# A change to a kernel

A Trainium2 kernel in raw Bass. Each change is traced through the code before it is run; then its result is given, and at the end why.

## The inputs

From the reference program:

~~~python
D_MODEL = 1024
BATCH = 1
SEQ = 256
DEPTH = 2
N_EVEN = (DEPTH + 1) // 2
N_ODD = DEPTH // 2
QBLK = 128
EPS = 1e-6
MASK_VALUE = -1e30
A_WIDTH = D_MODEL // 2
A_HEAD_DIM = 64
A_HEADS = A_WIDTH // (2 * A_HEAD_DIM)
B_WIDTH = D_MODEL - A_WIDTH
POOL_WINDOWS = (2, 4, 8, 16)
B_GROUPS = len(POOL_WINDOWS)
B_GROUP_DIM = B_WIDTH // B_GROUPS
AB_IN = 3 * A_WIDTH + B_WIDTH
C_HEAD_DIM = 64
C_Q_HEADS = D_MODEL // C_HEAD_DIM
C_KV_HEADS = 2
C_GROUP = C_Q_HEADS // C_KV_HEADS
C_WINDOW = 128
C_IN = (C_Q_HEADS + 2 * C_KV_HEADS) * C_HEAD_DIM
D_FF = 2816
CONV_W = 3
DEPTH_2 = 1
CHUNK = 64
D_CONV = 512
CONV_WIDTH = 31
N_HEADS = 8
HEAD_DIM = 64
D_ATTN = N_HEADS * HEAD_DIM
D_MIX = D_CONV + D_ATTN
Q_BLOCK = 128
N_IN = 2 * D_CONV + 3 * D_ATTN + N_HEADS
_drawn_inputs = setup_inputs
def setup_inputs(seed=0):
    out = dict(first_inputs(seed))
    for name, value in second_inputs(seed + 1).items():
        if name != "x":
            out[name + "_2"] = value
    return out
def setup_inputs(seed=0):
    import zlib
    import numpy as np
    out = dict(_drawn_inputs(seed))
    spreads = {}
    factors = {'a_q_norm': 4.709,
     'a_k_norm': 6.053,
     'a_sub_norm': 4.323,
     'c_norm': 7.127,
     'c_q_norm': 8.0,
     'c_k_norm': 8.0,
     'f_norm': 3.123,
     'f_conv_b': 3.071,
     'ffn1_norm_2': 3.961,
     'conv_b_2': 3.643,
     'conv_ln_b_2': 27.436,
     'out_norm_conv_2': 18.201,
     'out_norm_attn_2': 17.165,
     'ffn2_norm_2': 5.096,
     'c_sinks': 8.0,
     'mix_norm_2': 3.588,
     'conv_ln_g_2': 5.511}
    for name, (base, spread) in spreads.items():
        noise = np.random.default_rng([zlib.crc32(name.encode()), seed]).standard_normal(out[name].shape)
        drawn = base * np.exp(spread * noise) if base else spread * noise
        out[name] = __import__('jax').numpy.asarray(drawn.astype(out[name].dtype))
    for name, factor in factors.items():
        out[name] = (out[name] * factor).astype(out[name].dtype)
    return out
~~~

## The kernel

This version passes the check below. Parts that the changes do not touch are left out, as marked.

~~~python
from contextlib import ExitStack
import numpy as np
from concourse import mybir
ALU = mybir.AluOpType
ACT = mybir.ActivationFunctionType
F32 = mybir.dt.float32
F32R = mybir.dt.float32r
P = 128
S = 256
DT = 8
FT = 22
NR = 3
NH = 4
# ... lines 14 to 53 left out
    project("w_in", (1024, 1536), (1152, 1664), (1280, 1792), (2048, 2176), (1408, 1920), (2304, 2432))
    rows("w_out", 2, 3, 0, 1)
    ffn("ffn2_w13", "ffn2_w2")
    return plan
PLAN = chunk_plan()
NCH = len(PLAN)
class Steps:
    def __init__(self, sem):
        self.sem, self.n = sem, 0
    def up(self):
        self.n += 1
        return self.sem, 1
def place(*order):
    return {e: i + 1 for i, e in enumerate(order)}
SPANS = ((0, 128, 128), (128, 384, 256))
FP = FT // 2
L0, F0, L1, F1, F2, MIX, F3 = range(7)
FFNS = {F0: 0, F1: 1, F2: 2, F3: 3}
NARROW = 2
# ... lines 73 to 78 stand in the diff
SUMS = {L0: 2, F0: 6, L1: 9, F1: 13, F2: 17, MIX: 20, F3: 24}
L0_M = place(4, 6, 0, 5, 1, 7, 2, 3)
L0_MM = place(0, 2, 1, 3)
LAST = {FIRST[ph + 1] - 1: ph for ph in (L0, F0, L1, F1, F2, MIX)}
USED = place(*[i for i in range(NCH - 1) if i not in LAST])
L0_CHUNK = {"q1": 0, "q0": 1, "q2": 2, "q3": 3, "u0": 4, "u1": 5, "v0": 6, "v1": 7}
L1_CHUNK = {"q0": 45, "q1": 46, "kv": 47, "q2": 48, "q3": 49}
MIX_CHUNK = {"a1": 120, "a2": 121, "a0": 122, "a3": 123, "fl": 124, "q0": 125, "q1": 126, "q2": 127, "v0": 128,
             "q3": 129, "v1": 130}
MIX_E = place(1, 2, 0, 3)
MIX_GLU = place(1, 2, 0, 3)
LEAD = 4
EARLY = 20
MIX_M = place(4, 5, 6, 7, 0, 1, 2, 3)
POOL_TAPS = place(*[(0, j) for j in range(31)], *[(3, j) for j in range(EARLY, 31)])
DVE_TAPS = place(*[(1, j) for j in range(LEAD)], *[t for j in range(31 - LEAD) for t in ((2, j), (1, j + LEAD))],
                 *[(2, j) for j in range(31 - LEAD, 31)])
PRODUCTS = place(*[t for t in POOL_TAPS if t[1] > 0])
def low_done(i):
    return 4 if i == 0 else i + 5
def program(nc, x, wst, par_d, cst_d, bias_a_d, bias_c_d, invcnt_d, wgroup_d, fin_d, out):
    ctx = ExitStack()
    with ctx:
        def sb(name, shape, dt=F32, where=ctx):
            return where.enter_context(nc.sbuf_tensor(name, shape, dt))
        def sem(name):
            return ctx.enter_context(nc.semaphore(name))
# ... lines 106 to 109 left out
        raw = sb("raw", [P, NR, 2048])
        whi = sb("whi", [P, NH, 2048], F32R)
        wlo = sb("wlo", [P, NH, 2048], F32R)
        gain_x = sb("gain_x", [P, DT + DT * S])
        X = gain_x[:, DT:].rearrange("p (a b) -> p a b", a=DT)
        G2 = sb("G2", [P, DT, 2, S], F32R)
        Ghi, Glo = G2[:, :, 0, :], G2[:, :, 1, :]
        cst = sb("cst", [P, NCST])
        par = sb("par", [P, NPAR])
        with ExitStack() as reg:
            bias = sb("bias", [P, 16 * S], F32, reg)
        sb("below_LR", [P, 8 * S])
        LR = sb("LR", [P, DT, S], F32R)
        R = sb("R", [P, S])
        Rt = sb("Rt", [P, S])
        rcol = sb("rcol", [P, 2])
        sq = sb("sq", [P, 2, 512])
        acc = sb("acc", [P, 512])
        eps = sb("eps", [P, 1])
        sb("off_64", [P, 8])
        with ExitStack() as reg:
            A2 = sb("A2", [P, FT, 2, S], F32R, reg)
            Ahi, Alo = A2[:, :, 0, :], A2[:, :, 1, :]
            E2 = A2[:, FT - DT:FT, :, :]
# ... lines 134 to 139 stand in the diff
            QK = sb("QK", [P, 9, S], F32, reg)
            QR = sb("QR", [P, 2, 512], F32, reg)
            Vt = sb("Vt", [P, 2, 512], F32, reg)
            Pb = sb("Pb", [P, NB, 2, 384], F32, reg)
            PT = sb("PT", [P, 2, 2, 384], F32, reg)
            UP = sb("UP", [P, 4, 288], F32, reg)
            Y = sb("Y", [P, 4, S], F32, reg)
            Ob = sb("Ob", [P, 4, S], F32, reg)
            T = sb("T", [P, 4, 288], F32, reg)
            st = sb("st", [P, NB, 32], F32, reg)
            PR = Ob
            OR = QR[:, :, :].rearrange("p a (b c) -> p (a b) c", b=2)
            lamt = sb("lamt", [P, 8], F32, reg)
            gsc = sb("gsc", [P, 4], F32, reg)
        upper = bias[:, 2048:4096].rearrange("p (a b) -> p a b", a=8)
        invcnt = upper[:, 0:4, :]
        wgroup = upper[:, 4:6, :]
        xt_ap = bias[:, 2048:4096].rearrange("p (t d) -> p t d", t=2)
        fin = bias[:, 1024:2048]
# ... lines 159 to 164 left out
        def f(ap):
            return ap.bitcast(F32)
# ... lines 167 to 174 left out
        cs = [slice(h * 512, h * 512 + 512) for h in range(2)]
# ... lines 176 to 180 left out
        s_raw = [sem(f"s_raw{i}") for i in range(NR)]
        s_out = sem("s_out")
        s_hi, s_lo, s_used = sem("s_hi"), sem("s_lo"), sem("s_used")
        s_acc, s_x, s_ghi, s_glo = sem("s_acc"), sem("s_x"), sem("s_ghi"), sem("s_glo")
        s_sq, s_sum, s_nrm, s_rt, s_R, s_Rlog = (sem(n) for n in ("s_sq", "s_sum", "s_nrm", "s_rt", "s_R", "s_Rlog"))
# ... lines 186 to 191 left out
        s_sc, s_bias, s_mx, s_exp, s_prob, s_rec, s_prob2 = (
            sem(n) for n in ("s_sc", "s_bias", "s_mx", "s_exp", "s_prob", "s_rec", "s_prob_mix"))
        s_ta, s_tb, s_pt0, s_pta, s_ptb, s_ptb2, s_pv, s_vt = (
            sem(n) for n in ("s_ta", "s_tb", "s_pt_l0", "s_pta", "s_ptb", "s_ptb_mix", "s_pv", "s_vt"))
        s_m0, s_m1, s_m2, s_mhi = sem("s_m_l0"), sem("s_m_l1"), sem("s_m_mix"), sem("s_mhi")
        s_lsum, s_lexp, s_lam, s_gsc, s_eps = sem("s_lsum"), sem("s_lexp"), sem("s_lam"), sem("s_gsc"), sem("s_eps")
        s_o, s_z, s_zln, s_zr, s_on, s_u, s_pool, s_mm, s_mmhi, s_upz = (
            sem(n) for n in ("s_o", "s_z", "s_zln", "s_zr", "s_on", "s_u", "s_pool", "s_mm", "s_mmhi", "s_upz"))
        s_k, s_kv, s_ksq, s_kb, s_kln, s_kn, s_sd, s_sink, s_o1 = (
            sem(n) for n in ("s_k", "s_kv", "s_ksq", "s_kb", "s_kln", "s_kn", "s_sd", "s_sink", "s_o1"))
        s_ga, s_sg, s_glu, s_tapp, s_tapd, s_tape, s_prod, s_up30 = (
            sem(n) for n in ("s_ga", "s_sg", "s_glu", "s_tapp", "s_tapd", "s_tape", "s_prod", "s_up30"))
        s_fz, s_fm, s_f1, s_fd, s_tz, s_cum1, s_lr0, s_cum, s_lr = (
            sem(n) for n in ("s_fz", "s_fm", "s_f1", "s_fd", "s_tz", "s_cum1", "s_lr0", "s_cum", "s_lr"))
        s_o2, s_n, s_nln, s_nr = sem("s_o2"), sem("s_n"), sem("s_nln"), sem("s_nr")
        s_xs, s_xc, s_xq, s_xln, s_xr, s_xm, s_xsi, s_xq2 = (
            sem(n) for n in ("s_xs", "s_xc", "s_xq", "s_xln", "s_xr", "s_xm", "s_xsi", "s_xq2"))
        s_on2, s_mh2 = sem("s_on2"), sem("s_mh2")
        s_xt, s_xtc, s_last, s_lsq, s_lf, s_lr2, s_sqa = (
# ... lines 211 to 216 stand in the diff
            for j in range(4):
                ws = slice(512 * j + (DT if j else 0), 512 * j + DT + 512)
                sp.dma_start(gain_x[:, ws], x[:, ws]).then_inc(s_xin[j], 16)
            sp.dma_start(cst[:, 0:128], cst_d[:, 0:128]).then_inc(s_ones, 16)
            for j in range(2):
                ws = slice(1024 * j, 1024 * j + 1024)
                sp.dma_start(raw[:, 1, ws], wst[1][:, ws]).then_inc(s_w1[j], 16)
            sp.dma_start(raw[:, 2, :], wst[2][:, :]).then_inc(s_raw[2], 16)
            sp.dma_start(cst[:, 128:NCST], cst_d[:, 128:NCST]).then_inc(s_cst, 16)
            for i in range(3, NCH):
                if i == FIRST[F0] + 9:
                    sp.wait_ge(s_nlo, 2)
                    sp.dma_start(bias[:, :], bias_c_d).then_inc(s_bc, 16)
                if i == FIRST[F1] + 5:
                    sp.wait_ge(s_glo, 8 * F1 + 8)
                    sp.dma_start(fin, fin_d).then_inc(s_fin, 16)
                sp.wait_ge(s_lo, low_done(i - NR))
                w = slice(0, widths[i])
                sp.dma_start(raw[:, i % NR, w], wst[i][:, w]).then_inc(s_raw[i % NR], 16)
                if i == 3:
                    sp.dma_start(par[:, :], par_d).then_inc(s_par, 16)
                if i == 4:
                    sp.dma_start(bias[:, 0:4 * S], bias_a_d).then_inc(s_ba, 16)
                if i == 5:
                    sp.dma_start(wgroup, two(wgroup_d)).then_inc(s_wg, 16)
                    sp.dma_start(invcnt, invcnt_d.rearrange("p (a b) -> p a b", a=4)).then_inc(s_ic, 16)
            for n, (t, h) in enumerate(((0, 0), (0, 1), (1, 0), (1, 1))):
                sp.wait_ge(s_last, n + 1)
                sp.dma_start(out[0, t * P:t * P + P, cs[h]], xt_ap[:, t, cs[h]]).then_inc(s_out, 16)
            sp.wait_ge(s_out, 64)
        @block.tensor
        def _(pe):
            def mm(o, a, b, start, stop):
                return pe.matmul(o, a, b, start=start, stop=stop, skip_group_check=True)
            def three(o, lh, ll, rh, rl, first, last):
                mm(o, lh, rh, first, False)
# ... lines 253 to 259 stand in the diff
                    pe.wait_ge(s_lo, low_done(i))
                for n in range(2):
                    for k in range(4 * h, 4 * h + 4):
                        if n == 0 and ph is not None:
                            pe.wait_ge(s_glo, 8 * ph + k + 1)
                        if n == 0 and i == 1 and k % 4 == 0:
                            pe.wait_ge(s_lo, 5 + k // 4)
                        ws = slice(n * P, n * P + P)
                        last = three(bank[b][:, n * S:n * S + S], h3[:, k, ws], l3[:, k, ws], G[:, k, 0, :], G[:, k, 1, :],
                                     k == 0 and n == 0, k == DT - 1)
                if h == 1:
                    last.then_inc(s_used, 1)
            def first_chunk(b):
                h3, l3 = weights(0, DT)
                for j in range(4):
                    for n in range(2):
                        ws = slice(n * P, n * P + P)
                        for k in (2 * j, 2 * j + 1):
                            if n == 0:
                                pe.wait_ge(s_glo, k + 1)
                                pe.wait_ge(s_lo, j + 1)
                            last = three(bank[b][:, n * S:n * S + S], h3[:, k, ws], l3[:, k, ws], Ghi[:, k, :], Glo[:, k, :],
                                         k == 0 and n == 0, k == DT - 1)
                last.then_inc(s_used, 1)
            def wide(b, i, h, ph=None, normed=None):
                h3, l3 = weights(i, DT)
                if h == 0:
                    pe.wait_ge(s_lo, low_done(i))
                for n in range(2):
                    for k in range(4 * h, 4 * h + 4):
# ... lines 290 to 293 left out
                        ws = slice(n * P, n * P + P)
                        mm(bank[b + n], h3[:, k, ws], G2[:, k, :, :].rearrange("p a s -> p (a s)"), k == 0, False)
                        last = mm(bank[b + n][:, 0:S], l3[:, k, ws], G2[:, k, 0, :], False, k == DT - 1)
                if h == 1:
                    last.then_inc(s_used, 1)
            def tokens_first(b, i):
                h3, l3 = weights(i, DT)
                pe.wait_ge(s_lo, low_done(i))
                for t in range(2):
                    for k in range(DT):
                        xs = slice(t * P, t * P + P)
                        last = three(bank[b][:, t * S:t * S + S], Ghi[:, k, xs], Glo[:, k, xs], h3[:, k, :], l3[:, k, :],
                                     k == 0, k == DT - 1)
                last.then_inc(s_used, 1)
# ... lines 308 to 324 left out
            def add_rows(ph, i, j, hi, lo, first, last, tiles_ready, frees, kt2, tokens_out=False):
                h3, l3 = weights(i, 2)
                pe.wait_ge(s_lo, low_done(i))
                halves = 1 if tokens_out else 2
                def one(kk, b, h):
                    k = 2 * j + kk
                    if tokens_out:
                        xs, ws = slice(b // 2 * P, b // 2 * P + P), slice(b % 2 * 512, b % 2 * 512 + 512)
                        return three(bank[at(ph, b)][:, :], hi[:, k, xs], lo[:, k, xs], h3[:, kk, ws], l3[:, kk, ws],
                                     first and kk == 0, last and kk == 1)
                    ws = slice((2 * b + h) * P, (2 * b + h) * P + P)
                    return three(bank[at(ph, b)][:, h * S:h * S + S], h3[:, kk, ws], l3[:, kk, ws], hi[:, k, :], lo[:, k, :],
                                 first and kk == 0 and h == 0, last and kk == 1)
                if last:
                    tiles_ready(2 * j)
                    tiles_ready(2 * j + 1)
                    for b in range(4):
                        for h in range(halves):
                            for kk in range(2):
                                done = one(kk, b, h)
                        done.then_inc(s_acc, 1)
                    return
                for kk in range(2):
                    tiles_ready(2 * j + kk)
                    for b in range(4):
                        if first and kk == 0:
                            frees(b)
                        for h in range(halves):
                            done = one(kk, b, h)
                done.then_inc(s_used, 1)
            def down_wide(ph, i, j, ready, free):
                h3, l3 = weights(i, 2)
                pe.wait_ge(s_lo, low_done(i))
                ready(2 * j)
                for b in range(8):
# ... lines 360 to 362 left out
                    ws = slice(b * P, b * P + P)
# ... lines 364 to 367 left out
                    if j == FP - 1 and b % 2 == 1:
                        done.then_inc(s_acc, 1)
                if j < FP - 1:
                    done.then_inc(s_used, 1)
            def up_conv(ph, frees):
                n = FFNS[ph]
                c0 = FIRST[ph]
# ... lines 375 to 384 left out
                for p in range(NARROW, FP):
                    for e in range(2):
# ... lines 387 to 389 left out
                        elif p == NARROW + 1:
# ... lines 391 to 396 left out
            def up_wide(ph, frees):
                n = FFNS[ph]
                c0 = FIRST[ph]
# ... lines 400 to 406 left out
                for p in range(1, FP):
                    b = at(ph, 4 - 4 * (p % 2))
                    for e in range(2):
                        if p > 1:
                            pe.wait_ge(s_ev, 22 * n + 2 * (p - 2) + e + 1)
                        elif e == 1:
# ... lines 413 to 415 left out
            def ffn(ph, frees):
                n = FFNS[ph]
                c0 = FIRST[ph]
# ... lines 419 to 422 left out
                def tiles_ready(k):
                    if k % 2 == 0:
                        pe.wait_ge(s_alo, FP * n + k // 2 + 1)
# ... lines 426 to 428 left out
                for j in range(FP):
                    if ph == F3:
                        add_rows(ph, c0 + 22 + j, j, Ahi, Alo, j == 0, j == FP - 1, tiles_ready, out_free, FP, True)
# ... lines 432 to 445 left out
            def scores(n, q, k, banks, extra=None):
                for m in range(2):
                    rows_ = slice(64 * m, 64 * m + 64)
                    for qb, (c0, c1, nk) in enumerate(SPANS):
                        o, qs = bank[banks[m]][:, c0:c1], slice(qb * P, qb * P + P)
# ... lines 451 to 478 left out
            def l0():
# ... lines 480 to 513 left out
                def out_free(b):
                    if b < 2:
                        pe.wait_ge(s_bias, 16)
                    elif b == 2:
# ... lines 518 to 520 left out
                def rows(n, j):
                    add_rows(L0, FIRST[L0] + 8 + n, j, Mhi, Mlo, n == 0, n == 3, tiles_ready, out_free, 4)
# ... lines 523 to 579 left out
            def l1():
                u0 = UNIT[L1]
                def score(i, banks):
# ... lines 583 to 585 left out
                    elif i == 4:
# ... lines 587 to 590 left out
                def turn(i):
# ... lines 592 to 596 left out
                    def frees6():
                        if 0 < i < 3:
                            pe.wait_ge(s_ptb, i)
                        elif i:
# ... lines 601 to 603 left out
                def value(i):
# ... lines 605 to 609 left out
                    elif i == 1:
# ... lines 611 to 614 left out
                def out_free(b):
                    if b < 2:
                        pe.wait_ge(s_bias, 4 * (u0 + 4))
                    elif b == 2:
# ... lines 619 to 621 left out
                def rows(j):
                    add_rows(L1, FIRST[L1] + 5 + j, j, Mhi, Mlo, j == 0, j == 3, tiles_ready, out_free, 4)
                c0 = FIRST[L1]
# ... lines 625 to 631 left out
                pe.wait_ge(s_lo, low_done(c0 + 2))
                for k in range(DT):
                    three(bank[0][:, 0:S], h3[:, k, 0:P], l3[:, k, 0:P], Ghi[:, k, :], Glo[:, k, :], k == 0, k == DT - 1)
                for t in range(2):
                    for k in range(DT):
                        xs = slice(t * P, t * P + P)
                        last = three(bank[0][:, S + t * P:S + t * P + P], Ghi[:, k, xs], Glo[:, k, xs],
                                     h3[:, k, P:S], l3[:, k, P:S], k == 0, k == DT - 1)
                last.then_inc(s_used, 1)
# ... lines 641 to 685 left out
            def mix():
                u0 = UNIT[MIX]
                c0 = FIRST[MIX]
# ... lines 689 to 718 left out
                def out_free(b):
                    if b < 2:
                        pe.wait_ge(s_bias, 4 * (u0 + 4))
                    elif b == 2:
# ... lines 723 to 725 left out
                def rows(n, j):
                    add_rows(MIX, c0 + 11 + n, j, Mhi, Mlo, n == 0, n == 3, tiles_ready, out_free, 4)
                def forget():
                    h3, l3 = weights(c0 + 4, DT)
                    pe.wait_ge(s_lo, low_done(c0 + 4))
                    for k in range(DT):
                        last = three(bank[2][:, 0:S], h3[:, k, :], l3[:, k, :], Ghi[:, k, :], Glo[:, k, :], k == 0, k == DT - 1)
                    last.then_inc(s_used, 1)
# ... lines 734 to 737 left out
                def conv_sum(n, i):
                    if i == 0:
                        pe.wait_ge(s_tapp, POOL_TAPS[0, 30])
                    elif i == 3:
# ... lines 742 to 760 left out
                pe.wait_ge(s_x, 4 * F2 + 1)
                half(1, c0, 0, MIX)
                half(3, c0 + 1, 0)
                norm_sum(MIX, True)
                half(1, c0, 1, MIX)
# ... lines 766 to 821 left out
            def ffn0_free(b):
                if b in (4, 5):
                    pe.wait_ge(s_m0, L0_M[7])
                elif b == 6:
# ... lines 826 to 828 left out
            def ffn1_free(b):
                if b in (4, 5):
                    pe.wait_ge(s_bias, 4 * (UNIT[L1] + 8))
                elif b == 6:
# ... lines 833 to 837 left out
            def ffn3_free(b):
                if b in (4, 5):
                    pe.wait_ge(s_xln, 2)
                elif b == 6:
                    pe.wait_ge(s_ptb2, 4)
                else:
                    pe.wait_ge(s_nln, 1)
            l0()
            ffn(F0, ffn0_free)
            l1()
            ffn(F1, ffn1_free)
            ffn(F2, ffn2_free)
            mix()
            ffn(F3, ffn3_free)
        @block.scalar
        def _(act):
            own = Steps(s_sca)
            def table():
                act.preload_act_table_set(LN_EXP)
            def copy(o, i):
# ... lines 858 to 869 stand in the diff
                    for j_ in (j, j + 1):
                        act.wait_ge(s_x, 4 * ph + j_ + 1)
                        for n in (2 * j_, 2 * j_ + 1):
                            act.activation((E2 if nxt in (F0, F1) else G2)[:, n, 0, :], X[:, n, :], ACT.Identity,
                                           scale=col(GAIN[nxt], n)).then_inc(s_ghi, 1)
                    for j_ in (j, j + 1):
                        if j == 2:
                            act.wait_ge(s_sum, SUMS[nxt] - (2 if nxt in (L1, MIX) else 3))
                        act.activation(two(sq[:, j_ % 2, :]), X[:, 2 * j_:2 * j_ + 2, :], ACT.Square).then_inc(s_sq, 1)
            def norm_log(ph, n):
                if ph != L0:
                    table()
                act.wait_ge(s_nrm, ph + 1)
                act.activation(Rt[:, :], bank[at(ph, 3)][:, 0:S], ACT.Ln, bias=eps[:, 0:1], scale=1.0 / 1024).then_inc(s_rt, 1)
                act.wait_ge(s_rt, ph + 1)
                act.activation(R[:, :], Rt[:, :], ACT.Exp, scale=-0.5).then_inc(s_Rlog, 1)
            def ffn(ph):
                n = FFNS[ph]
                conv = n if n < 2 else None
                c0 = FIRST[ph]
                def gate(p):
                    b = p % 2
                    if conv is not None:
                        act.wait_ge(s_tap, 8 * (FP * n + p + 1))
                    else:
                        act.wait_ge(s_cr, FP * (n - 2) + p + 1)
                    act.activation(Cb[:, b, 0:2, :], Cb[:, b, 0:2, :], ACT.Silu).then_inc(s_silu, 1)
                def side(p, e):
                    act.wait_ge(s_used, USED[c0 + 2 * p + e])
                    if conv is not None:
                        b, o = at(ph, 4 - 4 * (p % 2)) + 2 * e, Hb[:, p % 2, 2 * e:2 * e + 2, 2:S + 2]
                        if e == 0:
                            act.wait_ge(s_tap, 8 * (FP * n + p - 1))
                    else:
                        b, o = at(ph, 4 - 4 * (p % 2)) + 2 * e, Cb[:, p % 2, 2 * e:2 * e + 2, :]
                        if e == 0 and p >= 2:
                            act.wait_ge(s_mul, FP * n + p - 1)
                    copy(o, psum[:, b:b + 2, S:512]).then_inc(s_side, 1)
                def normal_high(h):
                    act.wait_ge(s_yn, 2 * n + h + 1)
                    ks = slice(4 * h, 4 * h + 4)
                    copy(Ghi[:, ks, :], Yn[:, ks, :]).then_inc(s_nhi, 1)
                def a_high(p):
                    act.wait_ge(s_mul, FP * n + p + 1)
                    copy(Ahi[:, 2 * p:2 * p + 2, :], Ab[:, p % 2, :, :]).then_inc(s_ahi, 1)
                for p in range(FP):
                    for i in ((2, 3) if p == 0 else (4, 5) if p == 1 else (2 * p + 3,)):
                        high(c0 + i)
                    if p >= 2:
                        a_high(p - 2)
                    if p >= 1:
                        high(c0 + 2 * p + 4)
# ... lines 922 to 929 left out
                    elif p == 0:
                        act.wait_ge(s_nrm, ph + 1)
                        act.activation(Rt[:, :], bank[at(ph, 3)][:, 0:S], ACT.Sqrt, bias=eps[:, 0:1], scale=1.0 / 1024).then_inc(s_rt, 1)
                    if conv is not None:
                        if p == 0:
                            normal_high(0)
                            normal_high(1)
                        if p >= NARROW:
                            side(p, 0)
                            side(p, 1)
                        for e in range(4):
                            ch = (e // 2) * FT + 2 * p + e % 2
                            if e % 2 == 0:
                                act.wait_ge(s_ev, 22 * n + 2 * p + e // 2 + 1)
                            if e == 0 and p >= 2:
                                act.wait_ge(s_mul, FP * n + p - 1)
                            act.activation(Cb[:, p % 2, e, :], Hb[:, p % 2, e, 2:S + 2], ACT.Identity,
                                           scale=col(f"conv{conv}", 2 * 44 + ch), bias=col(f"convb{conv}", ch)).then_inc(s_t2, 1)
                    else:
                        side(p, 0)
                        side(p, 1)
                a_high(FP - 2)
                gate(FP - 1)
# ... lines 953 to 959 stand in the diff
                        for t in range(2):
                            for h in range(2):
                                act.wait_ge(s_xt, 2 * t + h + 1)
                                copy(xt_ap[:, t, cs[h]], bank[at(F3, 4 + 2 * t + h)]).then_inc(s_xtc, 1)
            def q_square(u):
                act.wait_ge(s_qn, u + 1)
                if u % 4 >= 2:
                    act.wait_ge(s_qk, u - 1)
                act.activation(sq[:, u % 2, :], QR[:, u % 2, :], ACT.Square).then_inc(s_qsq, 1)
            def q_factor(u, b):
                act.wait_ge(s_blk, u + 1)
                act.activation(sq[:, u % 2, :], bank[b][:, :], ACT.Ln, bias=eps[:, 0:1], scale=1.0 / 64).then_inc(s_qln, 1)
                act.wait_ge(s_qln, u + 1)
                act.activation(sq[:, u % 2, :], sq[:, u % 2, :], ACT.Exp, scale=-0.5).then_inc(s_qrs, 1)
            def exps(n, e):
                act.wait_ge(s_mx, n + 1)
                for m in range(2):
                    for qb, (c0, c1, nk) in enumerate(SPANS):
                        k_ = 2 * m + qb
# ... lines 979 to 987 left out
            def first():
                for j in range(4):
                    ws = slice(512 * j, 512 * j + 512)
                    act.dma_start(raw[:, 0, ws], wst[0][:, ws]).then_inc(s_w0[j], 16)
                table()
                for j in range(4):
                    ws = slice(512 * j, 512 * j + 512)
# ... lines 995 to 997 left out
                    copy(whi[:, 0, ws], raw[:, 0, ws]).then_inc(s_hi, 1)
# ... lines 999 to 1002 left out
                for j in range(2):
                    ws = slice(1024 * j, 1024 * j + 1024)
                    act.wait_ge(s_w1[j], 16)
                    copy(whi[:, 1, ws], raw[:, 1, ws]).then_inc(s_hi, 1)
# ... lines 1007 to 1010 left out
                high(2)
            def l0():
                def turned(i):
# ... lines 1014 to 1016 left out
                    copy(PT[:, i % 2, 0, :], bank[2][:, 0:384]).then_inc(s_pt0, 1)
                def take(i):
                    act.wait_ge(s_pv, i + 1)
                    copy(Ob[:, i, :], bank[6][:, 0:S])
                    act.activation(Y[:, i, :], bank[6][:, 0:S], ACT.Square).then_inc(s_o, 1)
                def out(i):
# ... lines 1023 to 1027 left out
                    copy(Mhi[:, i, :], Ob[:, i, :]).then_inc(s_mhi, 1)
# ... lines 1029 to 1037 left out
                high(3)
                q_factor(0, 7)
                high(4)
                q_factor(1, 7)
                q_square(2)
                high(5)
                high(6)
# ... lines 1045 to 1047 left out
                high(7)
                exps(1, 1)
                high(8)
# ... lines 1051 to 1054 left out
                high(9)
                act.wait_ge(s_used, USED[L0_CHUNK["v0"]])
                take_v(0, 0, 5)
                high(10)
                exps(3, 0)
                act.wait_ge(s_used, USED[L0_CHUNK["v1"]])
# ... lines 1061 to 1071 left out
                high(11)
                out(1)
                group(3, 4)
                high(12)
                out(2)
                out(3)
                high(13)
            def l1():
# ... lines 1080 to 1084 left out
                def turned(i):
# ... lines 1086 to 1088 left out
                    copy(PT[:, i % 2, :, :].rearrange("p m k -> p (m k)")[:, 0:512], bank[3][:, :]).then_inc(s_pta, 1)
                def out(i):
                    act.wait_ge(s_pv, u0 + i + 1)
                    copy(Mhi[:, i, :], bank[7 if i < 2 else 2][:, 0:S]).then_inc(s_o1, 1)
                c0 = FIRST[L1]
                high(c0 + 2)
                high(c0 + 3)
                norm_log(L1, 1)
                q_square(4)
                high(c0 + 4)
                act.wait_ge(s_used, USED[L1_CHUNK["kv"]])
# ... lines 1100 to 1112 left out
                high(c0 + 5)
# ... lines 1114 to 1122 left out
                high(c0 + 6)
# ... lines 1124 to 1135 left out
                high(c0 + 7)
# ... lines 1137 to 1140 left out
                high(c0 + 8)
                high(c0 + 9)
# ... lines 1143 to 1145 left out
                high(c0 + 10)
            def mix():
                u0 = UNIT[MIX]
                c0 = FIRST[MIX]
# ... lines 1150 to 1164 left out
                def probs(i):
                    e = i % NB
                    act.wait_ge(s_rec, i + 1)
                    for m in range(2):
                        for qb, (c0_, c1, nk) in enumerate(SPANS):
# ... lines 1170 to 1173 left out
                def turned(i):
# ... lines 1175 to 1178 left out
                    copy(tflat[:, 0:512], bank[3][:, :]).then_inc(s_pta, 1)
                    act.wait_ge(s_tb, u0 + i + 1)
                    copy(tflat[:, 512:768], bank[2][:, S:512]).then_inc(s_ptb2, 1)
                def out(i):
                    act.wait_ge(s_pv, u0 + i + 1)
                    act.wait_ge(s_glu, 4)
                    copy(OR[:, i, :], bank[7][:, 0:S])
# ... lines 1186 to 1195 left out
                def forget_copy():
                    act.wait_ge(s_cum1, 1)
                    copy(LR[:, 0, :], w1).then_inc(s_lr0, 1)
                def att_factor():
                    act.wait_ge(s_n, 1)
                    act.activation(acc[:, 0:S], bank[3][:, 0:S], ACT.Ln, bias=eps[:, 0:1], scale=1.0 / 512).then_inc(s_nln, 1)
                    act.wait_ge(s_nln, 1)
                    act.activation(acc[:, 0:S], acc[:, 0:S], ACT.Exp, scale=-0.5).then_inc(s_nr, 1)
                def att_high(i):
                    act.wait_ge(s_on2, i + 1)
                    copy(Mhi[:, 4 + i, :], OR[:, i, :]).then_inc(s_mh2, 1)
                def conv_square(i):
                    act.wait_ge(s_xc, i + 1)
                    act.activation(UP[:, i, 0:S], Y[:, i, :], ACT.Square).then_inc(s_xq, 1)
                def conv_silu(i):
                    act.wait_ge(s_xm, i + 1)
                    act.activation(Y[:, i, :], Y[:, i, :], ACT.Silu, scale=col("ln_g", i), bias=col("ln_b", i)).then_inc(s_xsi, 1)
                def conv_high(i):
                    act.wait_ge(s_on2, 4 + i + 1)
                    copy(Mhi[:, i, :], Y[:, i, :]).then_inc(s_mh2, 1)
                def conv_factor(n, b):
                    act.wait_ge(s_xs, n + 2)
# ... lines 1218 to 1228 stand in the diff
                sigmoid(0)
                products(0, 1, 7)
                sigmoid(3)
                products(0, 7, 8)
                high(c0 + 7)
                products(0, 8, 12)
                high(c0 + 8)
                products(0, 12, 14)
                table()
                forget_log()
                high(c0 + 9)
                products(0, 14, 15)
                forget_copy()
                products(0, 15, 19)
                high(c0 + 10)
                products(0, 19, 20)
                exps(u0, 0)
                act.wait_ge(s_used, USED[MIX_CHUNK["v0"]])
                take_v(3, 0, 0)
                products(0, 20, 23)
                exps(u0 + 1, 1)
                high(c0 + 11)
# ... lines 1251 to 1253 left out
                high(c0 + 12)
# ... lines 1255 to 1262 left out
                act.wait_ge(s_used, USED[MIX_CHUNK["v1"]])
# ... lines 1264 to 1268 left out
                high(c0 + 13)
# ... lines 1270 to 1293 left out
                high(c0 + 14)
# ... lines 1295 to 1300 left out
                high(c0 + 15)
                high(c0 + 16)
# ... lines 1303 to 1321 left out
            ffn(F0)
            residual(F0)
            l1()
            residual(L1)
            ffn(F1)
            residual(F1)
            ffn(F2)
            residual(F2)
            mix()
            residual(MIX)
            ffn(F3)
            last()
        @block.vector
        def _(dve):
            own = Steps(s_vec)
            def TT(o, a, b, op):
                return dve.tensor_tensor(o, a, b, op)
            def TS1(o, a, s1, op):
                return dve.tensor_scalar(o, a, s1, None, op)
            def STT(o, a, s, b, op0, op1):
# ... lines 1342 to 1349 stand in the diff
                    xs, b = X[:, 2 * j:2 * j + 2, :], at(ph, 2 * j)
                    dve.wait_ge(s_acc, 4 * ph + j + 1)
                    if ph in (L0, L1, MIX):
                        TT(xs, two(bank[at(ph, j)][:, :]), xs, ALU.add).then_inc(s_x, 1)
                    else:
                        STT(xs, psum[:, b:b + 2, S:512], SCALE[ph], xs, ALU.mult, ALU.add).then_inc(*own.up())
                        dve.wait_ge(s_vec, own.n)
                        STT(xs, psum[:, b:b + 2, 0:S], SCALE[ph], xs, ALU.mult, ALU.add).then_inc(s_x, 1)
                def lows(j):
                    for n in (2 * j, 2 * j + 1):
                        dve.wait_ge(s_ghi, 8 * nxt + n + 1)
                        g = E2 if nxt in (F0, F1) else G2
                        STT(g[:, n, 1, :], X[:, n, :], col(GAIN[nxt], n), f(g[:, n, 0, :]), ALU.mult, ALU.subtract).then_inc(s_glo, 1)
                for j in (0, 2):
                    add(j)
                    add(j + 1)
                    lows(j)
                    lows(j + 1)
            def ffn(ph):
                n = FFNS[ph]
                conv = n if n < 2 else None
                c0 = FIRST[ph]
# ... lines 1372 to 1375 left out
                def normal_low(h):
                    dve.wait_ge(s_nhi, 2 * n + h + 1)
                    ks = slice(4 * h, 4 * h + 4)
                    TT(Glo[:, ks, :], Yn[:, ks, :], f(Ghi[:, ks, :]), ALU.subtract).then_inc(s_nlo, 1)
                def taps(p, tap):
                    if p == 0 and tap:
                        dve.wait_ge(s_pad, n + 1)
                    for e in range(4):
                        ch = (e // 2) * FT + 2 * p + e % 2
                        if tap:
                            dve.wait_ge(s_t2, 4 * (FP * n + p) + e + 1)
                        else:
                            dve.wait_ge(s_tap, 8 * (FP * n + p) + e + 1)
                        STT(Cb[:, p % 2, e, :], Hb[:, p % 2, e, tap:tap + S], col(f"conv{conv}", tap * 44 + ch),
                            Cb[:, p % 2, e, :], ALU.mult, ALU.add).then_inc(s_tap, 1)
                for p in range(FP):
# ... lines 1392 to 1400 left out
                    elif p == 0:
                        dve.wait_ge(s_rt, ph + 1)
                        dve.reciprocal(R[:, :], Rt[:, :]).then_inc(s_R, 1)
                    for e in range(2):
                        if conv is not None and p >= NARROW:
                            o, b0 = Hb[:, b, 2 * e:2 * e + 2, 2:S + 2], at(ph, 4 - 4 * b) + 2 * e
                            dve.wait_ge(s_side, SIDE[n, p, e])
                            TT(o, psum[:, b0:b0 + 2, 0:S], o, ALU.add).then_inc(s_ev, 1)
                        elif conv is not None:
                            dve.wait_ge(s_used, USED[c0 + 2 * p + e])
                            TT(Hb[:, b, 2 * e:2 * e + 2, 2:S + 2], two(bank[at(ph, 2 * p + e)][:, :]), Rb(), ALU.mult).then_inc(s_ev, 1)
                        else:
                            o, b0 = Cb[:, b, 2 * e:2 * e + 2, :], at(ph, 4 - 4 * b) + 2 * e
                            dve.wait_ge(s_side, SIDE[n, p, e])
                            TT(o, psum[:, b0:b0 + 2, 0:S], o, ALU.add).then_inc(s_ev, 1)
                    if conv is None:
                        dve.wait_ge(s_ev, 22 * n + 2 * p + 2)
                        if p == 0:
                            dve.wait_ge(s_R, n + 1)
                        TT(Cb[:, b, :, :], Cb[:, b, :, :], R[:, :].unsqueeze(1).broadcast_to([P, 4, S]), ALU.mult).then_inc(s_cr, 1)
                    if conv is not None:
                        if p == 0:
                            normal_low(0)
                            normal_low(1)
# ... lines 1425 to 1431 stand in the diff
                e = u % 2
                dve.wait_ge(s_used, USED[i])
                if u % 4 == 0:
                    dve.wait_ge(s_Rlog, n)
                if u % 4 >= 2:
                    dve.wait_ge(s_qk, u - 1)
                TT(two(QR[:, e, :]), two(bank[b][:, :]), Rb(), ALU.mult).then_inc(s_qn, 1)
            def q_scale(u, *dst):
                e = u % 2
                dve.wait_ge(s_qrs, u + 1)
                for h, (g, d) in enumerate(dst):
                    last = STT(d, QR[:, e, h * S:h * S + S], g, sq[:, e, h * S:h * S + S], ALU.mult, ALU.mult)
                last.then_inc(s_qk, 1)
            def columns(n):
                dve.wait_ge(s_col, n + 1)
                dve.tensor_copy(rcol[:, :], bank[(3, 7, 7)[n]][:, S:S + 2]).then_inc(s_rcol, 1)
            def biased(n, e, banks, bias_of, init_of):
                for m in range(2):
                    dve.wait_ge(s_sc, 2 * n + m + 1)
                    for qb, (c0, c1, nk) in enumerate(SPANS):
# ... lines 1452 to 1455 left out
            def first():
                dve.memset(eps[:, :], EPS).then_inc(s_eps, 1)
                for j in range(4):
                    ws = slice(512 * j, 512 * j + 512)
                    def low_half(n):
                        dve.wait_ge(s_ghi, n + 1)
                        STT(Glo[:, n, :], X[:, n, :], gain_x[:, n:n + 1], f(Ghi[:, n, :]), ALU.mult, ALU.subtract).then_inc(s_glo, 1)
                    dve.wait_ge(s_xin[j], 16)
                    low_half(2 * j)
                    dve.wait_ge(s_hi, j + 1)
                    TT(wlo[:, 0, ws], raw[:, 0, ws], f(whi[:, 0, ws]), ALU.subtract).then_inc(s_lo, 1)
                    low_half(2 * j + 1)
                for j in range(2):
                    ws = slice(1024 * j, 1024 * j + 1024)
                    dve.wait_ge(s_hi, 5 + j)
                    TT(wlo[:, 1, ws], raw[:, 1, ws], f(whi[:, 1, ws]), ALU.subtract).then_inc(s_lo, 1)
# ... lines 1472 to 1474 left out
            def l0():
# ... lines 1476 to 1482 left out
                def bias_in(i):
                    if i == 0:
                        dve.wait_ge(s_ba, 16)
                    elif i == 3:
                        dve.wait_ge(s_tb, 1)
                    biased(i, i % NB, (0, 1), lambda m: bias[:, i * S:i * S + S], lambda m: -3e38)
                def combine(i):
# ... lines 1490 to 1497 left out
                    for qb, (c0, c1, nk) in enumerate(SPANS):
                        TS1(Pb[:, e, 1, c0:c1], Pb[:, e, 1, c0:c1], st[:, e, 22 + qb:23 + qb], ALU.mult).then_inc(*own.up())
                    for qb, (c0, c1, nk) in enumerate(SPANS):
                        dve.wait_ge(s_vec, own.n - 1 + qb)
                        last = STT(Pb[:, e, 0, c0:c1], Pb[:, e, 0, c0:c1], st[:, e, 20 + qb:21 + qb], Pb[:, e, 1, c0:c1],
                                   ALU.mult, ALU.subtract)
# ... lines 1504 to 1514 left out
                def lam():
                    dve.wait_ge(s_lexp, 1)
                    TT(lamt[:, 4:5], lamt[:, 2:3], lamt[:, 3:4], ALU.subtract).then_inc(*own.up())
                    dve.wait_ge(s_vec, own.n)
                    TS1(lamt[:, 6:7], lamt[:, 4:5], 0.8 - 0.6, ALU.add).then_inc(s_lam, 1)
                def take_u(c):
                    dve.wait_ge(s_used, USED[L0_CHUNK[f"u{c}"]])
# ... lines 1522 to 1524 left out
                def group(g, b):
                    dve.wait_ge(s_mmhi, L0_MM[g])
                    STT(Mlo[:, 4 + g, :], bank[b][:, 0:S], col("b_scale", g), f(Mhi[:, 4 + g, :]), ALU.mult, ALU.subtract).then_inc(s_m0, 1)
                def out(i):
# ... lines 1529 to 1531 left out
                    TT(Mlo[:, i, :], Ob[:, i, :], f(Mhi[:, i, :]), ALU.subtract).then_inc(s_m0, 1)
# ... lines 1533 to 1573 left out
            def l1():
                u0 = UNIT[L1]
                c0 = FIRST[L1]
# ... lines 1577 to 1581 left out
                def bias_in(i):
# ... lines 1583 to 1585 left out
                    elif i >= 3:
# ... lines 1587 to 1591 left out
                def normalise(i):
# ... lines 1593 to 1599 left out
                    for m in range(2):
                        for qb, (c0_, c1, nk) in enumerate(SPANS):
# ... lines 1602 to 1609 left out
                def out(i):
                    dve.wait_ge(s_o1, i + 1)
                    TT(Mlo[:, i, :], bank[7 if i < 2 else 2][:, 0:S], f(Mhi[:, i, :]), ALU.subtract).then_inc(s_m1, 1)
# ... lines 1613 to 1617 left out
                dve.wait_ge(s_used, USED[L1_CHUNK["kv"]])
# ... lines 1619 to 1666 left out
            def mix():
                u0 = UNIT[MIX]
                c0 = FIRST[MIX]
                def gates(i):
                    e = i % 2
                    dve.wait_ge(s_used, USED[MIX_CHUNK[f"a{i}"]])
                    if i == 1:
                        dve.wait_ge(s_Rlog, 3)
                    elif i != 2:
# ... lines 1676 to 1699 left out
                def forget_sum():
                    dve.wait_ge(s_used, USED[MIX_CHUNK["fl"]])
# ... lines 1702 to 1704 left out
                def forget_scan():
                    dve.wait_ge(s_f1, 1)
                    dve.wait_ge(s_fm, 1)
                    TT(w2, w2, w1, ALU.subtract).then_inc(s_fd, 1)
# ... lines 1709 to 1720 left out
                def att_low(i):
                    dve.wait_ge(s_mh2, i + 1)
                    TT(Mlo[:, 4 + i, :], OR[:, i, :], f(Mhi[:, 4 + i, :]), ALU.subtract).then_inc(s_m2, 1)
# ... lines 1724 to 1729 left out
                def square(i):
                    dve.wait_ge(s_xsi, i + 1)
                    TT(UP[:, i, 0:S], Y[:, i, :], Y[:, i, :], ALU.mult).then_inc(s_xq2, 1)
                def conv_scale(i):
                    dve.wait_ge(s_xr, 2)
                    STT(Y[:, i, :], Y[:, i, :], col("onc", i), Rt[:, :], ALU.mult, ALU.mult).then_inc(s_on2, 1)
                def conv_low(i):
                    dve.wait_ge(s_mh2, 4 + i + 1)
                    TT(Mlo[:, i, :], Y[:, i, :], f(Mhi[:, i, :]), ALU.subtract).then_inc(s_m2, 1)
                def take_q(i):
                    b = (3, 0, 1, 1)[i]
                    dve.wait_ge(s_used, USED[MIX_CHUNK[f"q{i}"]])
                    STT(QK[:, 2 * i, :], bank[b][:, 0:S], 0.125, R[:, :], ALU.mult, ALU.mult)
                    TT(QK[:, 2 * i + 1, :], bank[b][:, S:512], R[:, :], ALU.mult).then_inc(s_qk, 1)
                def bias_in(i):
                    if i == 3:
                        dve.wait_ge(s_tb, u0 + 1)
                    biased(u0 + i, i % NB, (4, 5), lambda m: mask, lambda m: -3e38)
                def inverse(i):
# ... lines 1749 to 1761 stand in the diff
                tap(1, 2)
                gates(0)
                tap(1, 3)
                tap(2, 0)
                tap(1, 4)
                tap(2, 1)
                low(c0 + 6)
                glu(0)
                tap(1, 5)
                tap(2, 2)
                tap(1, 6)
                tap(2, 3)
                gates(3)
                tap(1, 7)
                tap(2, 4)
                tap(1, 8)
                tap(2, 5)
                tap(1, 9)
                tap(2, 6)
# ... lines 1781 to 1900 left out
            def last():
                def add(n, t, h):
                    xs = xt_ap[:, t, cs[h]]
                    dve.wait_ge(s_acc, 4 * F3 + n + 1)
# ... lines 1905 to 1935 left out
            ffn(F2)
            residual(F2)
            mix()
            residual(MIX)
# ... lines 1940 to 1942 left out
        def _(pool):
            own = Steps(s_poo)
            sums = Steps(s_sum)
            def TT(o, a, b, op):
                return pool.tensor_tensor(o, a, b, op)
            def residual(ph):
                pool.wait_ge(s_sq, 4 + 4 * ph + 2)
                if ph == MIX:
# ... lines 1951 to 1958 left out
            def ffn(ph):
                n = FFNS[ph]
# ... lines 1961 to 1963 left out
                def a_low(p):
                    pool.wait_ge(s_ahi, FP * n + p + 1)
                    TT(Alo[:, 2 * p:2 * p + 2, :], Ab[:, p % 2, :, :], f(Ahi[:, 2 * p:2 * p + 2, :]), ALU.subtract).then_inc(s_alo, 1)
                def gate_up(p):
                    b = p % 2
                    pool.wait_ge(s_silu, FP * n + p + 1)
                    if p >= 2:
                        pool.wait_ge(s_alo, FP * n + p - 1)
# ... lines 1972 to 1975 left out
                for p in range(2, FP):
                    a_low(p - 2)
                    gate_up(p - 1)
                a_low(FP - 2)
                gate_up(FP - 1)
                a_low(FP - 1)
            def l0():
                def pooled(g):
# ... lines 1984 to 1996 left out
                    TT(UP[:, g, 16:272], T[:, 2, 0:S], UP[:, g, 16:272], ALU.subtract).then_inc(s_pool, 1)
# ... lines 1998 to 2011 left out
            def mix():
# ... lines 2013 to 2027 left out
                pool.wait_ge(s_glo, 8 * MIX + 8)
# ... lines 2029 to 2049 left out
            ffn(F2)
            residual(F2)
            mix()
            residual(MIX)
# ... lines 2054 to 2070 left out
    low = r // 8 % 2
# ... lines 2072 to 2083 left out
def lay_out(v):
# ... lines 2085 to 2094 left out
    for i, c in enumerate(plan):
# ... lines 2096 to 2101 left out
        elif c[0] == "heads":
# ... lines 2103 to 2155 left out
~~~

## The check

Each version is built for the chip and then run in the instruction-level simulator with its race detector on. The run must end, and the outputs must be finite and agree with the reference within bounds. A version can fail by a data race, a semaphore race, a deadlock, NaN or inf, wrong values, a read of memory that it has not written, or a refusal by the build. The simulator fills memory that was never written with NaN and refuses most reads of bytes that still belong to an earlier tile. The race detector takes semaphore waits and drains, with what follows from them, as order. Queue order serves between TensorE's matmuls and transposes, except in the row-tile case below; on another engine it does not order a compute instruction's write after an earlier compute instruction's read, whatever the distance. It also counts as data races, when nothing orders them, two engines on one PSUM bank and 32-partition quadrant, reads included; two matmuls from different row tiles of one tiling mode into one bank and quadrant; and two Pool instructions in which different Q7 cores both read or both write the same 16 partitions, the cores being counted from each operand's start partition. A wait on an engine's compute instruction covers its earlier compute instructions. Most reads of SBUF or PSUM bytes last written under another tensor's name are refused, padding included.

## Change 1, to the kernel above

~~~diff
--- before.py
+++ after.py
@@ -73,6 +73,12 @@
 SIDE = place(*[(n, p, e) for n in range(4) for p in range(NARROW if n < 2 else 0, FT // 2) for e in range(2)])
 FIRST = {L0: 0, F0: 12, L1: 45, F1: 54, F2: 87, MIX: 120, F3: 135}
 UNIT = {L0: 0, L1: 4, MIX: 12}
+EXTRA = {FIRST[MIX]: (0, 2048), FIRST[MIX] + 4: (4096, 5120)}
+RING = [i for i in range(NCH) if i not in EXTRA]
+SLOT = {i: n % NH for n, i in enumerate(RING)}
+FREED = {i: RING[n - NH] for n, i in enumerate(RING) if n >= NH}
+FREED.update({FIRST[MIX]: FIRST[F2] + 22 + 3, FIRST[MIX] + 4: FIRST[F2] + 22 + 5})
+AHEAD = {ph: FP + 2 if ph == F2 else FP - 1 for ph in FFNS}
 BASE = {L0: 0, F0: 0, L1: 4, F1: 4, F2: 0, MIX: 4, F3: 4}
 GAIN = {F0: "f_norm0", L1: "c_norm", F1: "f_norm1", F2: "ffn1_norm", MIX: "mix_norm", F3: "ffn2_norm"}
 SCALE = {L0: 1.0, F0: 1.0, L1: 1.0, F1: 1.0, F2: 0.5, MIX: 1.0}
@@ -134,6 +140,8 @@
             Hb = sb("Hb", [P, 2, 4, S + 2], F32, reg)
             Cb = sb("Cb", [P, 2, 4, S], F32, reg)
             Ab = sb("Ab", [P, 2, 2, S], F32, reg)
+        with ExitStack() as reg:
+            wextra = sb("wextra", [P, 6144], F32R, reg)
         with ExitStack() as reg:
             Mhi = sb("Mhi", [P, DT, S], F32R, reg)
             Mlo = sb("Mlo", [P, DT, S], F32R, reg)
@@ -211,6 +219,11 @@
             sem(n) for n in ("s_xt", "s_xtc", "s_last", "s_lsq", "s_lf", "s_lr2", "s_sqa"))
         s_vec, s_sca, s_poo = sem("s_vec"), sem("s_sca"), sem("s_poo")
         widths = [1024 if c[0] == "heads" else 2048 for c in PLAN]
+        def halves(i):
+            w = widths[i]
+            if i in EXTRA:
+                return tuple(wextra[:, a:a + w] for a in EXTRA[i])
+            return whi[:, SLOT[i], 0:w], wlo[:, SLOT[i], 0:w]
         block = ctx.enter_context(nc.Block())
         @block.sync
         def _(sp):
@@ -253,7 +266,7 @@
                 mm(o, lh, rl, False, False)
                 return mm(o, ll, rh, False, last)
             def weights(i, k):
-                return (v[:, i % NH, 0:widths[i]].rearrange("p (k n) -> p k n", k=k) for v in (whi, wlo))
+                return (v.rearrange("p (k n) -> p k n", k=k) for v in halves(i))
             def half(b, i, h, ph=None, G=G2):
                 h3, l3 = weights(i, DT)
                 if h == 0 and i > 1:
@@ -858,12 +871,12 @@
                 return act.activation(o, i, ACT.Copy)
             def high(i):
                 act.wait_ge(s_raw[i % NR], 16 * (i // NR + (1 if i % NR == 2 else 0)))
-                if i - NH in LAST:
-                    act.wait_ge(s_acc, 4 * LAST[i - NH] + 4)
-                elif i >= NH:
-                    act.wait_ge(s_used, USED[i - NH])
-                w = slice(0, widths[i])
-                copy(whi[:, i % NH, w], raw[:, i % NR, w]).then_inc(s_hi, 1)
+                if i in FREED:
+                    if FREED[i] in LAST:
+                        act.wait_ge(s_acc, 4 * LAST[FREED[i]] + 4)
+                    else:
+                        act.wait_ge(s_used, USED[FREED[i]])
+                copy(halves(i)[0], raw[:, i % NR, 0:widths[i]]).then_inc(s_hi, 1)
             def residual(ph):
                 nxt = ph + 1
                 for j in (0, 2):
@@ -953,7 +966,7 @@
                 a_high(FP - 1)
                 if ph == F3:
                     table()
-                for j in range(FP - 1):
+                for j in range(AHEAD[ph]):
                     if c0 + 25 + j < NCH:
                         high(c0 + 25 + j)
                     if ph == F3 and j == 0:
@@ -1218,11 +1231,8 @@
                     act.activation(Rt[:, :], bank[b][:, 0:S], ACT.Ln, bias=eps[:, 0:1], scale=1.0 / 512).then_inc(s_xln, 1)
                     act.wait_ge(s_xln, n + 1)
                     act.activation(Rt[:, :], Rt[:, :], ACT.Exp, scale=-0.5).then_inc(s_xr, 1)
-                high(c0 + 2)
                 norm_log(MIX, 2)
-                high(c0 + 3)
                 sigmoid(1)
-                high(c0 + 4)
                 high(c0 + 5)
                 sigmoid(2)
                 high(c0 + 6)
@@ -1342,8 +1352,8 @@
                 return dve.scalar_tensor_tensor(o, a, s, b, op0, op1)
             def low(i):
                 dve.wait_ge(s_hi, low_done(i))
-                w = slice(0, widths[i])
-                TT(wlo[:, i % NH, w], raw[:, i % NR, w], f(whi[:, i % NH, w]), ALU.subtract).then_inc(s_lo, 1)
+                h, l = halves(i)
+                TT(l, raw[:, i % NR, 0:widths[i]], f(h), ALU.subtract).then_inc(s_lo, 1)
             def residual(ph):
                 nxt = ph + 1
                 def add(j):
@@ -1425,7 +1435,7 @@
                         taps(p, 1)
                         if p > 0:
                             taps(p, 0)
-                for j in range(FP - 1):
+                for j in range(AHEAD[ph]):
                     if c0 + 25 + j < NCH:
                         low(c0 + 25 + j)
             def q_take(u, b, i, n):
@@ -1749,13 +1759,10 @@
                     e = i % NB
                     dve.wait_ge(s_exp, u0 + i + 1)
                     dve.reciprocal(st[:, e, 20:24], st[:, e, 8:12]).then_inc(s_rec, 1)
-                low(c0 + 2)
                 gates(1)
-                low(c0 + 3)
                 gates(2)
                 glu(1)
                 tap(1, 0)
-                low(c0 + 4)
                 tap(1, 1)
                 low(c0 + 5)
                 glu(2)
~~~

### Trace

1. The diff in order:
- Tables: EXTRA puts chunks 120 and 124 in a new buffer. RING, SLOT and FREED renumber the `whi`/`wlo` slots, and AHEAD sets prefetch counts.
- `wextra` [P, 6144] F32R goes in its own stack region, between the A2 region and the Mhi region.
- `halves(i)` returns the hi and lo access patterns of a chunk.
- PE `weights` uses `halves`.
- ACT `high` waits through FREED (`s_used`, `s_acc`) and writes `halves(i)[0]`.
- ACT ffn prefetch becomes `range(AHEAD[ph])`, and mix loses `high(c0+2..4)`.
- DVE `low` writes `halves(i)[1]`, its prefetch changes likewise, and mix loses `low(c0+2..4)`.

2. Tables by hand. FP = 11, NH = 4, FIRST[MIX] = 120, FIRST[F2] = 87. For i < 120, RING[n] = i, so SLOT = i%4 and FREED = i-4, as before. Then 121 has n=120: slot 0, freed by 116. 122: slot 1, by 117. 123: slot 2, by 118. 125 has n=123: slot 3, by 119. 126: slot 0, by 121. 127 by 122, 128 by 123, 129 by RING[123] = 125. From there i-4 again; 138 is freed by 134. Each freed chunk is the previous tenant of that slot. 119 and 134 are in LAST, so 125 and 138 wait on `s_acc`; USED holds all the others. The ring is consistent.

3. Names. `halves` is also a local in `add_rows` (`halves = 1 if tokens_out else 2`). Does that break `weights`? `add_rows` calls `weights(i, 2)`, a separate function whose `halves` resolves to program's own, and inside `add_rows` the name is used only as the count. No clash. `h3, l3 = weights(...)` unpacks a generator of two, as before. FP, NCH, NH and FFNS all stand above the new tables.

4. Widths. Chunk 120 feeds `half` with DT = 8 and 256 columns, so 2048 wide: hi 0:2048, lo 2048:4096. Chunk 124 is `fl`; `forget` multiplies `h3[:, k, :]` into one [128, S] output, so it is 128 columns per k, 1024 wide: hi 4096:5120, lo 5120:6144. The buffer is filled exactly. F32R destinations, with a bitcast F32 read of hi, match the operands used for `whi`/`wlo`; SBUF is writable by ACT and DVE.

5. Placement. A2 is 22*2*256*4 = 45056 bytes, 2048 per tile. Regions opened and closed at the same stack depth share a base, so `wextra` (24576 bytes) lies over A2 tiles 0-11, over Mhi (0-8192), Mlo (8192-16384) and QK rows 0-7 (16384-24576). QR starts at 25600, clear of it. The peak does not grow.

6. Are A2 tiles still needed when `high(120)` writes? Its hi covers tiles 0-3 and its lo tiles 4-7. `FREED[120] = 87+22+3 = 112`, the j = 3 chunk of F2, which reads tiles 6 and 7. `down_wide` goes through all eight b before `done.then_inc(s_used, 1)`, and PE goes through j in order, so USED[112] covers tiles 0-7. Chunk 124 covers tiles 8-11, read by j = 4 and 5, and waits on 114. The other users are ACT's `a_high`, which writes Ahi, and Pool's `a_low`, which reads Ahi and writes Alo. PE waits `s_alo` for tile pair j before reading, so `s_used` carries Pool's completion to ACT. DVE `low` waits `s_hi` at `low_done(i)`, which follows ACT's wait. Ordered for all four engines.

7. Could E2 overlap? `E2 = A2[:, 14:22]`, bytes 28672 up, and it serves F0 and F1 only. No overlap.

8. Prefetch count. F2 prefetch starts at c0+25 = 112. The old 10 trips reached 121; AHEAD = 13 reaches 124. Mix dropped exactly 122, 123 and 124 on both engines and goes on at c0+5 = 125. Every chunk from 2 on still gets one `high` and one `low` in index order, so `low_done(i) = i+5` and the raw counts hold. F0, F1 and F3 keep FP-1 = 10.

9. Does the longer prefetch close a cycle? `high(123)` waits USED[118] (j = 9), which needs `low(118)`, issued earlier on DVE. `high(122)` waits 117 and `high(124)` waits 114. None waits on `s_acc` of F2 or on MIX work. Raw: the DMA of 124 waits `low_done(121)`; `low(121)` needs `high(121)`, which waits 116. The DMA of 123 waits `low_done(120)`. The last F2 chunk 119 needs `low(119)`, which precedes these. ACT and DVE then reach their residuals. No cycle.

10. MIX start. PE runs `half(1, c0, 0, MIX)`, then `half(3, c0+1, 0)`, then `norm_sum`. ACT now goes straight to `norm_log(MIX, 2)`, whose `s_nrm` comes from that sum. DVE `gates(1)` waits `s_used` for 120 and `s_Rlog` 3. `sigmoid(1)` precedes `high(125)` on ACT, and `glu(1)` precedes `low(125)` on DVE, so they do not block each other. `high(125)` waits `s_acc` of F2, long met; `high(126)` waits 121, which PE finishes early.

11. Waits that left with the removed calls. `high(c0+3)` had carried the `s_acc` wait; ACT's residual already waits `s_x` from DVE, which waited all four `s_acc` of F2. DVE lost three `s_hi` waits on ACT; `gates(1)` has `s_Rlog` 3, which covers ACT's residual work. Bodies of `gates` and `sigmoid` are partly left out, but QR and later buffers lie outside `wextra`.

12. Who writes `wextra` bytes before PE's last read? `take_q` writes QK rows 0-7 after `s_used` of q0..q3 (125 and later), which counts chunk 124's increment. The definitions of w1 and w2 are left out; `forget_sum` waits on `fl` first. Mhi is written by `att_high`/`conv_high` after ACT has waited USED[127] in `high(c0+11)`, past chunk 120; Mlo follows through `s_mh2`. Chunk 120's bytes were last written as `wextra` when read, and QK, Mhi and Mlo are rewritten under their own names before use. F3 rewrites A2 tiles before reading.

13. Weighing: no fault was met. The riskiest access is ACT's and DVE's write of `wextra` over A2 while F2's down projection still runs. `FREED.update({FIRST[MIX]: FIRST[F2] + 22 + 3, FIRST[MIX] + 4: FIRST[F2] + 22 + 5})` closes it exactly at tiles 7 and 11, and the `take_q` wait closes the other end. What remains is the left-out lines. The forecast is a pass.

Verdict before the run: it passes the check (chance of passing: 88 in 100).

### Result

The version passed the check.

## Why change 1 passed

A near version failed with a data race:

~~~text
RaceCondition: Single-core race (core 0)
WRITE(QR) without proper synchronization with prior op READ(wextra) which is PE instruction #4603, but this WRITE is only synchronized with PE instructions through #4598.
Prior Instruction I-5482 :  PE Matmult out=[dt.float32@psum_set+1536:[[4096, 128], [1, 256]]] in=[dt.float32r@G2_set+2048:[[4096, 128], [1, 256]], dt.float32r@wextra_set+7168:[[8192, 128], [1, 128]]] start_tensor_calc=False stop_tensor_calc=False tile_size=(128, 128) tile_position=(0, 0) 
[cut]
~~~

From that version to this one:

~~~diff
--- before.py
+++ after.py
@@ -74,9 +74,9 @@
 FIRST = {L0: 0, F0: 12, L1: 45, F1: 54, F2: 87, MIX: 120, F3: 135}
 UNIT = {L0: 0, L1: 4, MIX: 12}
-EXTRA = {FIRST[MIX]: 0, FIRST[MIX] + 1: 1}
+EXTRA = {FIRST[MIX]: (0, 2048), FIRST[MIX] + 4: (4096, 5120)}
 RING = [i for i in range(NCH) if i not in EXTRA]
 SLOT = {i: n % NH for n, i in enumerate(RING)}
 FREED = {i: RING[n - NH] for n, i in enumerate(RING) if n >= NH}
-FREED.update({FIRST[MIX]: FIRST[F2] + 22 + 3, FIRST[MIX] + 1: FIRST[F2] + 22 + 7})
+FREED.update({FIRST[MIX]: FIRST[F2] + 22 + 3, FIRST[MIX] + 4: FIRST[F2] + 22 + 5})
 AHEAD = {ph: FP + 2 if ph == F2 else FP - 1 for ph in FFNS}
 BASE = {L0: 0, F0: 0, L1: 4, F1: 4, F2: 0, MIX: 4, F3: 4}
@@ -142,5 +142,5 @@
             Ab = sb("Ab", [P, 2, 2, S], F32, reg)
         with ExitStack() as reg:
-            wextra = sb("wextra", [P, 2, 2, 2048], F32R, reg)
+            wextra = sb("wextra", [P, 6144], F32R, reg)
         with ExitStack() as reg:
             Mhi = sb("Mhi", [P, DT, S], F32R, reg)
@@ -221,8 +221,8 @@
         widths = [1024 if c[0] == "heads" else 2048 for c in PLAN]
         def halves(i):
-            w = slice(0, widths[i])
+            w = widths[i]
             if i in EXTRA:
-                return wextra[:, EXTRA[i], 0, w], wextra[:, EXTRA[i], 1, w]
-            return whi[:, SLOT[i], w], wlo[:, SLOT[i], w]
+                return tuple(wextra[:, a:a + w] for a in EXTRA[i])
+            return whi[:, SLOT[i], 0:w], wlo[:, SLOT[i], 0:w]
         block = ctx.enter_context(nc.Block())
         @block.sync
~~~

The tightest place is the upper edge of `wextra` against `QR`. Mhi (8192 bytes), Mlo (8192) and QK (9216) share its region, so `QR` occupies bytes 25600 to 29696. `sb("wextra", [P, 6144], F32R, reg)` ends at 24576. `EXTRA` fills it with chunk 120 (two halves of 2048) and the narrow forget chunk (two of 1024), and leaves chunk 121 in the ring.

The near version used `[P, 2, 2, 2048]`, 32768 bytes, and put `FIRST[MIX] + 1` in it. The message's PE read at `wextra_set+7168` is element 6144 + 1024: the low half of chunk 121, k = 4, byte 28672, inside `QR`. `G2_set+2048` is also k = 4 and `psum_set+1536` is bank 3, which fits `half(3, c0 + 1, ...)` in its second half.

The `QR` write was ordered only through PE #4598, before #4603. The writer is likely DVE's `gates(1)`, which waits for `a1`, chunk 120, and not for chunk 121; its writing lines are left out.

The deciding rule comes from the message: a write by one engine needs order, from waits or drains and what follows from them, after another engine's earlier read of the same bytes, even under another tensor's name. The other end, over A2, is held by `FREED.update`: chunks 112 and 114 are the last readers of tiles 7 and 11.

On a chip. No chip run of this version is shown, and a pass in the simulator leaves that open.

The trace in hindsight. The forecast was right for the right cause. Step 5 decided it: 24576 bytes against `QR` at 25600; step 4 gives the exact fill. Step 11 rested on left-out bodies of `gates` and `sigmoid`, and step 12 on left-out definitions of w1 and w2 and the place of `att_high`; the pass settles those for the checker. Step 13 ranked the A2 end as riskiest, while the near run failed at the other end, which step 5 had closed.

To carry over. When a prefetch buffer is laid over tensors of the next phase, compute its byte end against each of them, and for every overlapped tensor check that its first writer waits for the last matmul that reads those bytes.
